# A change to a kernel

A Trainium2 kernel in Tile for eight cores. Each change is traced through the code before it is run; then its result is given, and at the end why.

## The inputs

From the reference program:

~~~python
D_MODEL = 1024
BATCH = 1
SEQ = 256
DEPTH = 2
RMS_EPS = 1e-6
ROPE_THETA = 500000.0
SSD_HEAD_DIM = 64
SSD_D_INNER = D_MODEL
SSD_HEADS = SSD_D_INNER // SSD_HEAD_DIM
SSD_GROUPS = 4
SSD_D_STATE = 128
SSD_CONV = 4
SSD_CHUNK = 256
SSD_CONV_DIM = SSD_D_INNER + 2 * SSD_GROUPS * SSD_D_STATE
DIL_PAIRS = ((128, 1), (512, 4), (2048, 16))
DIL_HEAD_DIM = 64
DIL_HEADS_PER_GROUP = 8
DIL_HEADS = DIL_HEADS_PER_GROUP * len(DIL_PAIRS)
DIL_QKV = DIL_HEADS * DIL_HEAD_DIM
DIL_OUT = DIL_HEADS_PER_GROUP * DIL_HEAD_DIM
MOBA_HEAD_DIM = 64
MOBA_WIDTH = D_MODEL
MOBA_HEADS = MOBA_WIDTH // MOBA_HEAD_DIM
MOBA_BLOCK = 256
MOBA_TOPK = 3
MOBA_Q_CHUNK = 16
EVEN_IN_SIZES = (SSD_D_INNER, SSD_CONV_DIM, SSD_HEADS, DIL_QKV, DIL_QKV, DIL_QKV, DIL_OUT)
EVEN_IN = sum(EVEN_IN_SIZES)
EVEN_MIX = SSD_D_INNER + DIL_OUT
ODD_IN = 4 * MOBA_WIDTH
N_EVEN = (DEPTH + 1) // 2
N_ODD = DEPTH // 2
kernel_name = "hybrid_ssd_dilated_moba_trunk"
~~~

The reference program's inputs, by name, type and shape, before any split over the cores:

~~~text
x: bfloat16 [1, 256, 1024]
even_norm_w: bfloat16 [1, 1024]
even_w_in: bfloat16 [1, 1024, 8208]
even_conv_w: bfloat16 [1, 2048, 4]
even_conv_b: bfloat16 [1, 2048]
even_dt_bias: bfloat16 [1, 16]
even_a_log: bfloat16 [1, 16]
even_d_skip: bfloat16 [1, 16]
even_ssd_norm_w: bfloat16 [1, 1024]
even_q_norm: bfloat16 [1, 64]
even_k_norm: bfloat16 [1, 64]
even_w_out: bfloat16 [1, 1536, 1024]
odd_norm_w: bfloat16 [1, 1024]
odd_w_in: bfloat16 [1, 1024, 4096]
odd_q_norm: bfloat16 [1, 64]
odd_k_norm: bfloat16 [1, 64]
odd_w_out: bfloat16 [1, 1024, 1024]
~~~

## The kernel

This version passes the check below.

~~~python
from contextlib import ExitStack
import ml_dtypes
import numpy as np
import concourse.bass as bass
from concourse import mybir
BF = mybir.dt.bfloat16
F32 = mybir.dt.float32
HF = mybir.dt.float16
ACT = mybir.ActivationFunctionType
ALU = mybir.AluOpType
AX = mybir.AxisListType
NEG = -1e30
EPS = 1e-6
def input_shard_spec():
    cores = ("core_a", "core_b", "hbm")
    return {
        "even_dt_bias": (None, cores),
        "even_a_log": (None, cores),
        "even_d_skip": (None, cores),
        "even_ssd_norm_w": (None, cores),
        "even_w_out": (None, None, cores),
        "odd_norm_w": (None, cores),
        "odd_w_out": (None, None, cores),
    }
def _tables():
    p = np.arange(128)[:, None]
    c = np.arange(128)[None, :]
    ident = (p == c).astype(np.float32)
    tri = (p <= c).astype(np.float32)
    ones = np.ones((128, 128), np.float32)
    strict = (p > c).astype(np.float32)
    fold = (p % 64 == c[:, 0:64]).astype(np.float32)
    mats = np.concatenate([ident, ones, tri, ones, tri, strict, fold], axis=1)
    d = p - c
    keep = [(d >= 0) & (d <= 63), (d >= 0) & (d <= 64), (d >= 0) & (d % 2 == 0),
            (d >= 0) & (d % 8 == 0), (d >= 1) & (d <= 64), d >= 0]
    masks = np.where(np.concatenate(keep, axis=1), 0.0, NEG).astype(np.float32)
    order = np.concatenate([2 * np.arange(128) + b for b in range(2)])
    inv = (500000.0 ** (-np.arange(8, dtype=np.float32) * 2.0 / 16)).astype(np.float32)
    rope = []
    for tok in (order, np.arange(256)):
        ang = tok.astype(np.float32)[:, None] * inv[None, :]
        co, si = np.cos(ang), np.sin(ang)
        cs = np.concatenate([co, co], axis=1).reshape(2, 128, 16)
        sn = np.concatenate([si, -si], axis=1).reshape(2, 128, 16)
        rope += [cs, sn]
    rope = np.stack(rope).transpose(2, 0, 1, 3).reshape(128, 128)
    return (
        mats.astype(np.float16),
        ident.astype(ml_dtypes.bfloat16),
        masks.astype(ml_dtypes.bfloat16),
        np.ascontiguousarray(rope.astype(np.float32)),
    )
def kernel(tc, ins, outs):
    nc = tc.nc
    mm = nc.tensor.matmul
    tp = nc.tensor.transpose
    V, S, G = nc.vector, nc.scalar, nc.gpsimd
    mats_np, identb_np, masks_np, rope_np = _tables()
    identb_d = nc.inline_tensor(identb_np, name="identb_tbl")
    mats_d = nc.inline_tensor(mats_np, name="mats_tbl")
    masks_d = nc.inline_tensor(masks_np, name="masks_tbl")
    rope_d = nc.inline_tensor(rope_np, name="rope_tbl")
    groups = [list(range(8))]
    AG = "R p f -> S p R f"
    with ExitStack() as ctx:
        cp = ctx.enter_context(tc.sbuf_pool(name="cp", bufs=1))
        wk = ctx.enter_context(tc.sbuf_pool(name="wk", bufs=1))
        ps = ctx.enter_context(tc.tile_pool(name="ps", bufs=5, space=bass.MemoryType.PSUM))
        pacc = ctx.enter_context(tc.tile_pool(name="pacc", bufs=1, space=bass.MemoryType.PSUM))
        def bank(shape, dt=F32):
            return ps.tile(shape, dt, tag="ps", name="ps")
        ss_all = wk.tile([128, 8, 2], F32, name="ss_all")
        y_all = [wk.tile([128, 8, 128], HF, name=f"y_all{a}") for a in range(2)]
        o_all = [wk.tile([64, 8, 128], HF, name=f"o_all{a}") for a in range(2)]
        h1_all = [wk.tile([128, 8, 128], HF, name=f"h1_all{a}") for a in range(2)]
        ss1_all = wk.tile([128, 8, 2], F32, name="ss1_all")
        o1_all = [wk.tile([128, 8, 128], HF, name=f"o1_all{a}") for a in range(2)]
        fin_all = [wk.tile([128, 8, 128], BF, name=f"fin_all{a}") for a in range(2)]
        identb = cp.tile([128, 128], BF, name="identb")
        x_sb = wk.tile([128, 2, 1024], BF, name="x_sb")
        xr = ins["x"][0].rearrange("(a p) d -> p a d", p=128)
        matA = cp.tile([128, 256], HF, name="matA")
        matB = cp.tile([128, 576], HF, name="matB")
        rowA = cp.tile([128, 6], BF, name="rowA")
        rowQ = cp.tile([128, 4, 64], BF, name="rowQ")
        colN = cp.tile([128, 2], BF, name="colN")
        cw = cp.tile([128, 3, 4], BF, name="cw")
        cb = cp.tile([128, 3, 128], BF, name="cb")
        G.memset(cb[:], 0.0)
        nc.sync.dma_start(out=x_sb[:, 0, :], in_=xr[:, 0, :])
        nc.scalar.dma_start(out=identb[:], in_=identb_d[:, :])
        nc.scalar.dma_start(out=x_sb[:, 1, :], in_=xr[:, 1, :])
        S.preload_act_table_set("natural_log_exp_and_others")
        nc.scalar.dma_start(out=matA[:], in_=mats_d[:, 0:256])
        ident = matA[:, 0:128]
        ones = matA[:, 128:256]
        tri = matB[:, 0:128]
        T01 = matB[:, 0:256]
        m01 = matB[:, 0:384]
        strict = matB[:, 384:512]
        fold = matB[:, 512:576]
        pid = nc.sync.partition_id()
        par = pid // 2
        gpid = nc.gpsimd.partition_id()
        gpar = gpid // 2
        def load(eng, name, shape, src, dt=BF, pool=cp):
            t = pool.tile(shape, dt, name=name)
            eng.dma_start(out=t[:], in_=src)
            return t
        nw0 = load(G, "nw0", [128, 8], ins["even_norm_w"][0].rearrange("(p k) -> p k", k=8))
        cwr, cbr = ins["even_conv_w"][0], ins["even_conv_b"]
        G.dma_start(out=cw[:, 0, :], in_=cwr[bass.ds(gpid * 128, 128), :])
        G.dma_start(out=cw[:, 1:3, :], in_=cwr[1024:2048, :].rearrange("(j c) k -> c j k", j=2)[bass.ds(gpar * 128, 128), :, :])
        G.dma_start(out=cb[0:1, 0, :], in_=cbr[:, bass.ds(gpid * 128, 128)])
        G.dma_start(out=cb[0:1, 1:3, :], in_=cbr[:, 1024:2048].rearrange("o (j c) -> o j c", j=2)[:, :, bass.ds(gpar * 128, 128)])
        w0 = ins["even_w_in"][0]
        w0r = w0.rearrange("(p k) f -> p k f", k=8)
        w0h = w0[:, 3088:8208].rearrange("(p k) (j f) -> p k j f", k=8, f=512)
        wh = wk.tile([128, 8, 10, 64], BF, name="wh")
        wxbc = wk.tile([128, 3, 8, 128], BF, name="wxbc")
        wdt = wk.tile([128, 8, 2], BF, name="wdt")
        wz = wk.tile([128, 8, 128], BF, name="wz")
        def load_head(j):
            nc.sync.dma_start(out=wh[:, :, j, :], in_=w0h[:, :, j, bass.ds(pid * 64, 64)])
        nc.sync.dma_start(out=wxbc[:, 0], in_=w0r[:, :, bass.ds(pid * 128 + 1024, 128)])
        nc.sync.dma_start(out=wdt[:], in_=w0r[:, :, bass.ds(pid * 2 + 3072, 2)])
        nc.sync.dma_start(out=rowA[:, 0:2], in_=ins["even_dt_bias"][0:1, :].broadcast_to([128, 2]))
        nc.sync.dma_start(out=rowA[:, 2:4], in_=ins["even_a_log"][0:1, :].broadcast_to([128, 2]))
        nc.sync.dma_start(out=wxbc[:, 1], in_=w0r[:, :, bass.ds(par * 128 + 2048, 128)])
        nc.sync.dma_start(out=rowA[:, 4:6], in_=ins["even_d_skip"][0:1, :].broadcast_to([128, 2]))
        nc.sync.dma_start(out=rowQ[:, 0, :], in_=ins["even_q_norm"][0:1, :].broadcast_to([128, 64]))
        nc.sync.dma_start(out=wxbc[:, 2], in_=w0r[:, :, bass.ds(par * 128 + 2560, 128)])
        nc.sync.dma_start(out=rowQ[:, 1, :], in_=ins["even_k_norm"][0:1, :].broadcast_to([128, 64]))
        rope = load(nc.sync, "rope", [128, 4, 2, 16], rope_d[:, :].rearrange("p (a b c) -> p a b c", a=4, b=2), dt=F32)
        load_head(0)
        nc.sync.dma_start(out=matB[:], in_=mats_d[:, 256:832])
        for j in range(1, 6):
            load_head(j)
        nc.sync.dma_start(out=wz[:], in_=w0r[:, :, bass.ds(pid * 128, 128)])
        for j in (9, 6, 7, 8):
            load_head(j)
        masks = load(nc.sync, "masks", [128, 768], masks_d[:, :])
        x_own = load(nc.sync, "x_own", [128, 2, 128], xr[:, :, bass.ds(pid * 128, 128)])
        w_o0 = ins["even_w_out"][0]
        wo0 = load(nc.sync, "wo0", [128, 8, 128], w_o0[0:1024, :].rearrange("(r p) f -> p r f", p=128))
        wo0o = load(nc.sync, "wo0o", [64, 8, 128], w_o0[1024:1536, :].rearrange("(r p) f -> p r f", p=64))
        w1 = wk.tile([128, 8, 4, 128], BF, name="w1")
        w1r = ins["odd_w_in"][0].rearrange("(r p) (j f) -> p r j f", p=128, f=1024)
        wo1 = cp.tile([128, 8, 128], BF, name="wo1")
        def load_w1(j, lo=0, hi=8):
            nc.sync.dma_start(out=w1[:, lo:hi, j, :], in_=w1r[:, lo:hi, j, bass.ds(pid * 128, 128)])
        nc.sync.dma_start(out=colN[:, 0:1], in_=ins["even_ssd_norm_w"].rearrange("o p -> p o"))
        nc.sync.dma_start(out=colN[:, 1:2], in_=ins["odd_norm_w"].rearrange("o p -> p o"))
        for i, n in enumerate(("odd_q_norm", "odd_k_norm")):
            nc.sync.dma_start(out=rowQ[:, 2 + i, :], in_=ins[n][0:1, :].broadcast_to([128, 64]))
        load_w1(0, 0, 4)
        cc = ctx.enter_context(
            tc.collective(
                replica_groups=groups,
                shared_outs=[ss_all[:], ss1_all[:]]
                + [t[:] for t in y_all + o_all + h1_all + o1_all + fin_all],
                sems=12,
            )
        )
        sems = list(cc.sems)
        def gather(i, dst, src, pat=AG):
            inc = cc.remote_dma_broadcast_einops(dst, src, remote_sem=sems[i], repeat=pat)
            cc.wait_inc(sems[i], inc, acquire=[dst])
        raw = wk.tile([128, 3, 259], HF, name="raw")
        qz = wk.tile([128, 2, 256], HF, name="qz")
        qz1 = wk.tile([128, 2, 256], HF, name="qz1")
        wrm = cp.tile([128, 512], BF, name="wrm")
        nhalf = cp.tile([128, 6], F32, name="nhalf")
        V.memset(wrm[:], 0.0)
        V.memset(nhalf[:], -0.5)
        V.memset(raw[:, :, 0:3], 0.0)
        V.memset(qz[:], 0.0)
        V.memset(qz1[:], 0.0)
        q2T = wk.tile([128, 256], HF, name="q2T")
        V.memset(q2T[:], 0.0)
        vs = wk.tile([128, 2, 3, 65], HF, name="vs")
        v1 = wk.tile([128, 2, 2, 65], HF, name="v1")
        G.memset(vs[:], 1.0)
        G.memset(v1[:], 1.0)
        xaT = pacc.tile([128, 512], F32, tag="xaT", name="xaT")
        nw0f = cp.tile([128, 8], F32, name="nw0f")
        identf = cp.tile([128, 128], F32, name="identf")
        E = mybir.EngineType
        ctx.enter_context(tc.manual_schedule(engines={E.PE, E.DVE, E.Activation, E.Pool}))
        def warm(n, cols=512, t=xaT):
            for _ in range(n):
                mm(t[:, 0:cols], wrm[:, 0:128], wrm[:, 0:cols], start=True, stop=True)
        class Norm:
            def __init__(self, name, src, tables, sq=None):
                self.src = src
                self.n = n = src.shape[1]
                self.w = n
                self.cwt, self.swt = [t.rearrange("p a h e -> p (a h) e") for t in tables]
                self.sq = sq or wk.tile([128, n, 65], F32, name=f"sq{name}")
                self.ssq = wk.tile([128, self.w], F32, name=f"ssq{name}")
                self.rs = wk.tile([128, self.w], F32, name=f"rs{name}")
                self.ra = wk.tile([128, n, 16], F32, name=f"ra{name}")
                self.rb = wk.tile([128, n, 16], F32, name=f"rb{name}")
                self.rc = wk.tile([128, n, 16], F32, name=f"rc{name}")
                self.out = wk.tile([128, n, 64], HF, name=f"qn{name}")
            def square(self):
                S.activation(self.sq[:, :, 0:64], self.src, ACT.Square, scale=0.125)
            def turn(self):
                V.tensor_tensor(self.ra[:], self.src[:, :, 0:16], self.cwt, ALU.mult)
                V.tensor_tensor(self.rb[:], self.src[:, :, 0:16], self.swt, ALU.mult)
            def total(self):
                V.tensor_reduce(self.ssq[:, 0:self.n], self.sq[:], AX.X, ALU.add)
            def floor(self, eng, ms):
                eng.tensor_scalar(self.sq[:, :, 64], ms, EPS, None, ALU.mult)
            def scale(self):
                G.tensor_tensor(self.rs[:], self.ssq[:], nhalf[:, 0:self.w], ALU.pow)
            def join(self, eng=G):
                eng.tensor_tensor(self.rc[:, :, 0:8], self.ra[:, :, 0:8], self.rb[:, :, 8:16], ALU.add)
                eng.tensor_tensor(self.rc[:, :, 8:16], self.ra[:, :, 8:16], self.rb[:, :, 0:8], ALU.add)
            def finish(self):
                n = self.n
                V.tensor_tensor(self.out[:, :, 16:64], self.src[:, :, 16:64], self.rs[:, 0:n].unsqueeze(2).broadcast_to([128, n, 48]), ALU.mult)
                V.tensor_tensor(self.out[:, :, 0:16], self.rc[:], self.rs[:, 0:n].unsqueeze(2).broadcast_to([128, n, 16]), ALU.mult)
        ss0 = wk.tile([128, 2], F32, name="ss0")
        junk = wk.tile([128, 2, 1024], BF, name="junk")
        hT = wk.tile([128, 8, 256], HF, name="hT")
        pT = [bank([128, 2, 256], BF) for _ in range(4)]
        warm(6)
        for a in range(2):
            S.activation(junk[:, a, :], x_sb[:, a, :], ACT.Square, accum_out=ss0[:, a:a + 1])
            xv = x_sb[:, a, :].rearrange("t (p k) -> t k p", k=8)
            for k in range(8):
                tp(pT[k // 2][:, k % 2, 128 * a:128 * a + 128], xv[:, k, :], identb[:])
        V.tensor_copy(identf[:], identb[:])
        V.tensor_copy(nw0f[:], nw0[:])
        msr = wk.tile([128, 2, 2], F32, name="msr")
        ms0, r0 = msr[:, 0, :], msr[:, 1, :]
        rdiag = wk.tile([128, 2, 128], HF, name="rdiag")
        warm(6)
        def evac_h(k, eng):
            if eng is S:
                S.activation(hT[:, k, :], pT[k // 2][:, k % 2, :], ACT.Copy, scale=nw0f[:, k:k + 1])
            else:
                V.tensor_scalar(hT[:, k, :], pT[k // 2][:, k % 2, :], nw0f[:, k:k + 1], None, ALU.mult)
        evac_h(0, V)
        V.tensor_scalar(ms0, ss0[:], 1.0 / 1024, EPS, ALU.mult, ALU.add)
        evac_h(7, S)
        S.activation(r0, ms0, ACT.Ln)
        S.activation(r0, r0, ACT.Exp, scale=-0.5)
        evac_h(6, S)
        for k in (1, 2, 3, 4, 5):
            evac_h(k, V)
        for a in range(2):
            V.tensor_scalar(rdiag[:, a, :], ident, r0[:, a:a + 1], None, ALU.mult)
        hTp = hT[:].rearrange("p k (m b) -> p k b m", b=2)
        cwf = cp.tile([128, 3, 4], F32, name="cwf")
        V.tensor_copy(cwf[:], cw[:])
        diag = wk.tile([128, 3, 4, 128], HF, name="diag")
        for k in range(4):
            V.tensor_scalar(diag[:, 0, k, :], ident, cwf[:, 0, k:k + 1], None, ALU.mult)
            G.tensor_scalar(diag[:, 2, k, :], ident, cwf[:, 2, k:k + 1], None, ALU.mult)
        pxs = [bank([128, 1, 256])]
        def project_x(lo, hi):
            for k in range(lo, hi):
                mm(pxs[0][:, 0, :], wxbc[:, 0, k, :], hT[:, k, :], start=k == 0, stop=k == 7)
        project_x(0, 4)
        R0b = wk.tile([128, 256], F32, name="R0b")
        pR = bank([128, 256])
        mm(pR[:], ones, rdiag[:].rearrange("p a c -> p (a c)"), start=True, stop=True)
        S.copy(R0b[:], pR[:])
        pperm = bank([128, 2, 2])
        idv = identf[:].rearrange("p (m b) -> p b m", b=2)
        for a in range(2):
            for b in range(2):
                mm(pperm[64 * a:64 * a + 64, b, :], idv[:, b], msr[:, :, a], start=True, stop=True)
        pms = wk.tile([128, 2, 2], F32, name="pms")
        S.copy(pms[:], pperm[:])
        project_x(4, 8)
        pdt = bank([128, 2, 2])
        for a in range(2):
            for k in range(8):
                mm(pdt[:, a, :], hT[:, k, 128 * a:128 * a + 128], wdt[:, k, :], start=k == 0, stop=k == 7)
        bca = cp.tile([128, 6], F32, name="bca")
        V.tensor_copy(bca[:], rowA[:])
        V.tensor_tensor(raw[:, 0, 3:259], pxs[0][:, 0, :], R0b[:], ALU.mult)
        dtb = bca[:, 0:2]
        aneg = wk.tile([128, 2], F32, name="aneg")
        S.activation(aneg[:], bca[:, 2:4], ACT.Exp)
        dv = wk.tile([128, 2, 2], F32, name="dv")
        for a in range(2):
            V.scalar_tensor_tensor(dv[:, a, :], pdt[:, a, :], r0[:, a:a + 1], dtb, ALU.mult, ALU.add)
        dab = wk.tile([128, 4], F32, name="dab")
        dvf = dv[:].rearrange("p a h -> p (a h)")
        V.scalar_tensor_tensor(dab[:], dvf, -1.0, dvf, ALU.mult, ALU.max)
        S.activation(dab[:], dab[:], ACT.Exp, scale=-1.0)
        S.activation(dab[:], dab[:], ACT.Ln, bias=1.0)
        S.preload_act_table_set("exp_and_others")
        for k in range(4):
            V.tensor_scalar(diag[:, 1, k, :], ident, cwf[:, 1, k:k + 1], None, ALU.mult)
        dts = wk.tile([128, 2, 2], F32, name="dts")
        dtsf = dts[:].rearrange("p a h -> p (a h)")
        V.scalar_tensor_tensor(dtsf, dvf, 0.0, dab[:], ALU.max, ALU.add)
        av = wk.tile([128, 2, 2], F32, name="av")
        V.scalar_tensor_tensor(av[:], dts[:], -1.0, aneg[:].unsqueeze(1).broadcast_to([128, 2, 2]), ALU.mult, ALU.mult)
        av16 = wk.tile([128, 2, 2], HF, name="av16")
        G.tensor_copy(av16[:], av[:])
        dth = wk.tile([128, 2, 2], F32, name="dth")
        G.tensor_scalar(dth[:].rearrange("p a h -> p (a h)"), dtsf, 0.125, None, ALU.mult)
        rh = wk.tile([128, 4], F32, name="rh")
        r0h = rh[:, 0:2]
        G.tensor_scalar(r0h, r0, 0.5, None, ALU.mult)
        G.tensor_scalar(rh[:, 2:4], pms[:, :, 1], 0.5, None, ALU.mult)
        sqs = [wk.tile([128, 6, 65], F32, name=f"sq{n}0") for n in "qk"]
        for t in sqs:
            G.tensor_scalar(t[:, :, 64].rearrange("p (b h) -> p b h", b=2), pms[:, :, 0].unsqueeze(2).broadcast_to([128, 2, 3]), EPS, None, ALU.mult)
        def rope_tables(l, nh):
            cwt = cp.tile([128, 2, 2, nh, 16], F32, name=f"cwt{l}")
            swt = cp.tile([128, 2, 2, nh, 16], F32, name=f"swt{l}")
            w32 = cp.tile([128, 2, 16], F32, name=f"w32{l}")
            G.tensor_scalar(w32[:, 0, :], rowQ[:, 2 * l, 0:16], 0.125, None, ALU.mult)
            G.tensor_copy(w32[:, 1, :], rowQ[:, 2 * l + 1, 0:16])
            for u in range(2):
                for v in range(2):
                    n, b = (u, v) if l == 0 else (v, u)
                    for i, t in enumerate((cwt, swt)):
                        G.tensor_tensor(t[:, u, v],
                                        rope[:, 2 * l + i, b, :].unsqueeze(1).broadcast_to([128, nh, 16]),
                                        w32[:, n, :].unsqueeze(1).broadcast_to([128, nh, 16]), ALU.mult)
            wq = cp.tile([128, 1], F32, name=f"wq{l}")
            qk = cp.tile([128, 64], F32, name=f"qk{l}")
            G.tensor_tensor(qk[:], rowQ[:, 2 * l, :], rowQ[:, 2 * l + 1, :], ALU.mult)
            G.memset(qk[:, 0:16], 8.0)
            return cwt, swt, wq, qk
        def col_weight(wq, qk):
            junkw = wk.tile([128, 64], F32, name="junkw")
            V.tensor_tensor_reduce(out=junkw[:], in0=qk[:], in1=fold, op0=ALU.mult, op1=ALU.add,
                                   scale=0.125, scalar=0.0, accum_out=wq[:])
        ddiag = wk.tile([128, 128], HF, name="ddiag")
        for h in range(2):
            hs = slice(64 * h, 64 * h + 64)
            G.tensor_scalar(ddiag[:, hs], ident[:, hs], bca[:, 4 + h:5 + h], 0.5, ALU.mult, ALU.mult)
        cwt0, swt0, wq0, qk0 = rope_tables(0, 3)
        colf = cp.tile([128, 2], F32, name="colf")
        snw, nw1 = colf[:, 0:1], colf[:, 1:2]
        pxs.append(bank([128, 2, 256]))
        for k in range(8):
            mm(pxs[1][:, 0, :], wxbc[:, 1, k, :], hT[:, k, :], start=k == 0, stop=k == 7)
        for k in range(8):
            mm(pxs[1][:, 1, :], wxbc[:, 2, k, :], hT[:, k, :], start=k == 0, stop=k == 7)
        act = wk.tile([128, 3, 256], HF, name="act")
        thc = wk.tile([128, 3, 256], F32, name="thc")
        onesr = ones.unsqueeze(1).broadcast_to([128, 2, 128])
        def conv_bias(pc, j, jj):
            mm(pc[:, jj, :], cb[:, j, :], onesr, start=jj == 0, stop=False)
        def conv_mm(pc, j, jj, last):
            for k in range(4):
                mm(pc[:, jj, :], diag[:, j, k, :], raw[:, j, k:k + 256], start=False, stop=last and k == 3)
        V.tensor_tensor(raw[:, 1, 3:259], pxs[1][:, 0, :], R0b[:], ALU.mult)
        V.tensor_tensor(raw[:, 2, 3:259], pxs[1][:, 1, :], R0b[:], ALU.mult)
        pcx = bank([128, 1, 256])
        conv_bias(pcx, 0, 0)
        conv_mm(pcx, 0, 0, True)
        S.activation(thc[:, 0:1, :], pcx[:], ACT.Tanh, scale=0.5)
        pcb2 = bank([128, 2, 256])
        conv_bias(pcb2, 1, 0)
        conv_bias(pcb2, 2, 1)
        conv_mm(pcb2, 1, 0, False)
        conv_mm(pcb2, 2, 1, True)
        S.activation(thc[:, 1:3, :], pcb2[:], ACT.Tanh, scale=0.5)
        xsT, BT, CT = act[:, 0, :], act[:, 1, :], act[:, 2, :]
        V.scalar_tensor_tensor(act[:, 0:1, :], thc[:, 0:1, :], 1.0, pcx[:], ALU.add, ALU.mult)
        Ls = []
        for h in range(2):
            L = wk.tile([128, 2, 128], HF, name=f"L{h}")
            V.tensor_scalar(L[:, 0, :], strict, av[:, 0, h:h + 1], None, ALU.mult)
            V.tensor_scalar(L[:, 1, :], strict, av[:, 1, h:h + 1], None, ALU.mult)
            Ls.append(L)
        def project(t, n, b):
            for k in range(8):
                mm(t[:, 3 * b:3 * b + 3, :], hTp[:, k, b], wh[:, k, 3 * n:3 * n + 3, :], start=k == 0, stop=k == 7)
        pq = bank([128, 6, 64])
        for b in range(2):
            project(pq, 0, b)
        nq = Norm("q0", pq[:], (cwt0[:, 0], swt0[:, 0]), sqs[0])
        nq.square()
        V.scalar_tensor_tensor(act[:, 1:3, :], thc[:, 1:3, :], 1.0, pcb2[:], ALU.add, ALU.mult)
        nq.total()
        nq.scale()
        nq.turn()
        col_weight(wq0, qk0)
        nq.join(V)
        pxt = bank([128, 2, 128], HF)
        for a in range(2):
            tp(pxt[:, a, :], xsT[:, 128 * a:128 * a + 128], ident)
        pcb = bank([128, 384])
        mm(pcb[:, 0:256], BT[:, 0:128], CT, start=True, stop=False)
        mm(pcb[:, 256:384], BT[:, 128:256], CT[:, 128:256], start=False, stop=True)
        xdt = wk.tile([128, 2, 2, 64], HF, name="xdt")
        V.tensor_tensor(xdt[:], pxt[:].rearrange("p a (h e) -> p a h e", h=2), dth[:].unsqueeze(3).broadcast_to([128, 2, 2, 64]), ALU.mult)
        cbm = wk.tile([128, 384], HF, name="cbm")
        V.tensor_tensor(cbm[:], pcb[:], m01, ALU.mult)
        M, Es = [], []
        for h in range(2):
            L = Ls[h]
            pd = pacc.tile([128, 384], F32, tag=f"psc{h}", name=f"pd{h}")
            mm(pd[:, 0:256], L[:, 0, :], T01, start=True, stop=False)
            mm(pd[:, 128:256], av16[:, 1, h:h + 1].broadcast_to([128, 128]), tri, start=False, stop=False)
            mm(pd[:, 256:384], L[:, 1, :], tri, start=False, stop=True)
            e = wk.tile([128, 384], HF, name=f"E{h}")
            S.activation(e[:], pd[:], ACT.Exp)
            Es.append(e)
        pk = bank([128, 6, 64])
        for b in range(2):
            project(pk, 1, b)
        nk = Norm("k0", pk[:], (cwt0[:, 1], swt0[:, 1]), sqs[1])
        nk.square()
        for h in range(2):
            m = wk.tile([128, 384], HF, name=f"M{h}")
            V.tensor_tensor(m[:], cbm[:], Es[h][:], ALU.mult)
            M.append(m)
        nk.total()
        nk.scale()
        nq.finish()
        pz = bank([128, 2, 128])
        for a in range(2):
            for k in range(8):
                mm(pz[:, a, :], hT[:, k, 128 * a:128 * a + 128], wz[:, k, :], start=k == 0, stop=k == 7)
        thz = wk.tile([128, 2, 128], F32, name="thz")
        for a in range(2):
            S.activation(thz[:, a, :], pz[:, a, :], ACT.Tanh, scale=r0h[:, a:a + 1])
        py = bank([128, 2, 128])
        for a in range(2):
            mm(py[:, a, :], xsT[:, 128 * a:128 * a + 128], ddiag[:], start=True, stop=False)
            for h in range(2):
                hs = slice(64 * h, 64 * h + 64)
                mm(py[:, a, hs], M[h][:, 128 * a:128 * a + 128], xdt[:, 0, h, :], start=False, stop=a == 0 and h == 1)
                if a == 1:
                    mm(py[:, a, hs], M[h][:, 256:384], xdt[:, 1, h, :], start=False, stop=h == 1)
        sz = wk.tile([128, 2, 128], F32, name="sz")
        V.scalar_tensor_tensor(sz[:], thz[:], 1.0, pz[:], ALU.add, ALU.mult)
        nk.turn()
        nk.join()
        pqT = bank([128, 256], HF)
        p2T = pacc.tile([128, 2, 256], HF, tag="xaT", name="p2T")
        k01T = wk.tile([128, 256], HF, name="k01T")
        k2T = wk.tile([128, 256], HF, name="k2T")
        def transposed(nrm, dst01, dst2):
            for b in range(2):
                ts = slice(128 * b, 128 * b + 128)
                tp(dst01[:, ts], nrm.out[:, 3 * b:3 * b + 2, :].rearrange("p h e -> p (h e)"), ident)
                tp(dst2[:, ts], nrm.out[:, 3 * b + 1:3 * b + 3, :].rearrange("p h e -> p (h e)"), ident)
        pvs = [bank([128, 4, 64])]
        def project_v(b, lo, hi):
            for k in range(lo, hi):
                mm(pvs[b][:], hTp[:, k, b], wh[:, k, 6:10, :], start=k == 0, stop=k == 7)
        project_v(0, 0, 4)
        transposed(nq, pqT[:], p2T[:, 0, :])
        S.activation(q2T[64:128, :], p2T[64:128, 0, :], ACT.Copy, scale=wq0[64:128, :])
        project_v(0, 4, 8)
        pvs.append(bank([128, 4, 64]))
        project_v(1, 0, 2)
        nk.finish()
        V.tensor_scalar(qz[0:64, 0, :], pqT[0:64, :], wq0[0:64, :], None, ALU.mult)
        V.tensor_scalar(qz[64:128, 1, :], pqT[64:128, :], wq0[64:128, :], None, ALU.mult)
        pkT = bank([128, 256], HF)
        transposed(nk, pkT[:], p2T[:, 1, :])
        project_v(1, 2, 5)
        S.copy(k01T[:], pkT[:])
        yg = wk.tile([128, 2, 128], F32, name="yg")
        ssy = wk.tile([128, 2], F32, name="ssy")
        for a in range(2):
            V.scalar_tensor_tensor(yg[:, a, :], py[:, a, :], r0[:, a:a + 1], sz[:, a, :], ALU.mult, ALU.mult)
            S.activation(junk[:, a, 0:128], yg[:, a, :], ACT.Square, accum_out=ssy[:, a:a + 1])
        G.tensor_copy(w1[0:1, 4, 0, 0:1], yg[0:1, 1, 0:1])
        G.tensor_copy(w1[0:1, 0, 1, 0:1], yg[0:1, 1, 0:1])
        V.tensor_copy(k2T[:], p2T[:, 1, :])
        gather(0, ss_all[:], ssy[:])
        load_w1(0, 4, 8)
        load_w1(1)
        sg = wk.tile([128, 2, 64], F32, name="sg")
        thg = wk.tile([128, 2, 64], F32, name="thg")
        def evac_v(b):
            S.activation(vs[:, b, :, 0:64], pvs[b][:, 0:3, :], ACT.Copy, scale=pms[:, b, 1:2])
            S.activation(thg[:, b, :], pvs[b][:, 3, :], ACT.Tanh, scale=rh[:, 2 + b:3 + b])
        evac_v(0)
        nmb = wk.tile([128, 2], BF, name="nmb")
        yn = wk.tile([128, 2, 128], HF, name="yn")
        yT = wk.tile([128, 256], HF, name="yT")
        ident4 = identb[:].unsqueeze(1).broadcast_to([128, 4, 128])
        pscs, psTs, PTs = [], [], []
        junkm = wk.tile([128, 512], BF, name="junkm")
        nmf = wk.tile([128, 2], F32, name="nmf")
        def masked(b):
            psT = bank([128, 4, 128])
            for j, m in enumerate(((1, 4, 2, 3), (0, 1, 2, 3))[b]):
                mm(psT[:, j, :], masks[:, 128 * m:128 * m + 128], identb[:], start=j == 0, stop=False)
            psTs.append(psT)
        def scores(b):
            ts = slice(128 * b, 128 * b + 128)
            psc = pacc.tile([128, 512], F32, tag=f"psc{b}", name=f"psc{b}")
            order = ((0, 3, 1, 2), (0, 1, 2, 3))[b]
            for i, j in enumerate(order):
                k = (k01T[:, 0:128], k01T[:, 128:256], k01T[:, ts], k2T[:, ts])[i]
                q = (qz[:, 0, ts], qz[:, 0, ts], qz[:, 1, ts], q2T[:, ts])[i]
                mm(psc[:, 128 * j:128 * j + 128], q, k, start=i == 0, stop=i == 3)
            pscs.append(psc)
        def scores_t(b):
            ts = slice(128 * b, 128 * b + 128)
            ks = (k01T[:, 0:128], k01T[:, 128:256], k01T[:, ts], k2T[:, ts])
            qs = (qz[:, 0, ts], qz[:, 0, ts], qz[:, 1, ts], q2T[:, ts])
            for j in range(4):
                mm(psTs[b][:, j, :], ks[j], qs[j], start=False, stop=False)
        def soft(b):
            mm(psTs[b][:], nmb[:, b:b + 1].broadcast_to([128, 128]), ident4, start=False, stop=True)
            PT = wk.tile([128, 4, 128], HF, name=f"PT{b}")
            S.activation(PT[:], psTs[b][:], ACT.Exp)
            PTs.append(PT)
        scores(0)
        scores(1)
        project_v(1, 5, 8)
        evac_v(1)
        masked(0)
        scores_t(0)
        for b in range(2):
            mlo = 128 * (1 - b)
            V.tensor_tensor_reduce(out=junkm[:], in0=pscs[b][:], in1=masks[:, mlo:mlo + 512], op0=ALU.add, op1=ALU.min,
                                   scale=-1.0, scalar=3e38, accum_out=nmb[:, b:b + 1])
            if b == 0:
                ssg = wk.tile([128, 2], F32, name="ssg")
                G.tensor_tensor(ssg[:], ss_all[:, bass.ds(gpar * 2, 1), :], ss_all[:, bass.ds(gpar * 2 + 1, 1), :], ALU.add)
                G.tensor_scalar(ssg[:], ssg[:], 1.0 / 256, 4 * EPS, ALU.mult, ALU.add)
                rho = wk.tile([128, 2], F32, name="rho")
                G.tensor_tensor(rho[:], ssg[:], nhalf[:, 0:2], ALU.pow)
                G.tensor_copy(colf[:], colN[:])
        V.scalar_tensor_tensor(sg[:, 0, :], thg[:, 0, :], 1.0, pvs[0][:, 3, :], ALU.add, ALU.mult)
        G.tensor_scalar(sg[:, 0, :], sg[:, 0, :], rh[:, 2:3], None, ALU.mult)
        for a in range(2):
            V.tensor_scalar(yn[:, a, :], yg[:, a, :], rho[:, a:a + 1], None, ALU.mult)
        soft(0)
        masked(1)
        scores_t(1)
        soft(1)
        V.scalar_tensor_tensor(sg[:, 1, :], thg[:, 1, :], 1.0, pvs[1][:, 3, :], ALU.add, ALU.mult)
        pyT = bank([128, 2, 128], HF)
        for a in range(2):
            tp(pyT[:, a, :], yn[:, a, :], ident)
        oT = wk.tile([64, 256], HF, name="oT")
        oTv = oT[:].rearrange("p (m b) -> p b m", b=2)
        rden = wk.tile([128, 2], F32, name="rden")
        og = wk.tile([128, 2, 64], HF, name="og")
        xaV = pacc.tile([128, 512], F32, tag="xaT", name="xaV")
        pos = []
        for b in range(2):
            PT = PTs[b]
            po = bank([128, 65])
            pos.append(po)
            mm(po[:], PT[:, 0, :], vs[:, 0, 0, :], start=True, stop=False)
            mm(po[:], PT[:, 1, :], vs[:, 1, 0, :], start=False, stop=False)
            mm(po[:], PT[:, 2, :], vs[:, b, 1, :], start=False, stop=False)
            mm(po[:], PT[:, 3, :], vs[:, b, 2, :], start=False, stop=True)
        V.tensor_scalar(yT[:], pyT[:].rearrange("p a t -> p (a t)"), snw, None, ALU.mult)
        for a in range(2):
            gather(1 + 9 * a, y_all[a][:], yT[:, 128 * a:128 * a + 128])
        G.tensor_scalar(sg[:, 1, :], sg[:, 1, :], rh[:, 3:4], None, ALU.mult)
        xa = [pacc.tile([128, 128], F32, tag=f"psc{a}", name=f"xa{a}")[:] for a in range(2)]
        xTs = [bank([128, 128])[:] for _ in range(2)]
        for a in range(2):
            ts = slice(128 * a, 128 * a + 128)
            mm(xTs[a], x_own[:, a, :], identb[:], start=True, stop=False)
            mm(xa[a], identb[:], x_own[:, a, :], start=True, stop=False)
        poTs = []
        for b in range(2):
            V.reciprocal(rden[:, b:b + 1], pos[b][:, 64:65])
            V.scalar_tensor_tensor(og[:, b, :], pos[b][:, 0:64], rden[:, b:b + 1], sg[:, b, :], ALU.mult, ALU.mult)
            poT = bank([64, 128], HF)
            tp(poT[:], og[:, b, :], ident)
            poTs.append(poT)
        for b in range(2):
            V.tensor_copy(oTv[:, b], poTs[b][:])
        warm(1, 512, xaV)
        V.memset(w1[0:1, 0, 2, 0:1], 0.0)
        for a in range(2):
            gather(2 + 9 * a, o_all[a][:], oT[:, 128 * a:128 * a + 128])
        load_w1(2)
        cwt1, swt1, wq1, qk1 = rope_tables(1, 2)
        for a in range(2):
            ts = slice(128 * a, 128 * a + 128)
            for r in range(8):
                mm(xTs[a], wo0[:, r, :], y_all[a][:, r, :], start=False, stop=False)
        h1T = wk.tile([128, 256], HF, name="h1T")
        sq1 = wk.tile([128, 256], HF, name="sq1")
        pss = bank([128, 2])
        for a in range(2):
            ts = slice(128 * a, 128 * a + 128)
            for r in range(8):
                mm(xTs[a], wo0o[:, r, :], o_all[a][:, r, :], start=False, stop=r == 7)
            V.tensor_scalar(h1T[:, ts], xTs[a], nw1, None, ALU.mult)
            S.activation(sq1[:, ts], xTs[a], ACT.Square)
            gather(3 + a, h1_all[a][:], h1T[:, ts])
        def add_l0(a, part):
            src, w = ((y_all, wo0), (o_all, wo0o))[part]
            for r in range(8):
                mm(xa[a], src[a][:, r, :], w[:, r, :], start=False, stop=False)
        add_l0(0, 0)
        for a in range(2):
            ts = slice(128 * a, 128 * a + 128)
            mm(pss[:, a:a + 1], sq1[:, ts], ones[:, 0:1], start=True, stop=True)
        warm(2, 512, xaV)
        col_weight(wq1, qk1)
        ss1 = wk.tile([128, 2], F32, name="ss1")
        V.tensor_copy(ss1[:], pss[:])
        V.tensor_copy(w1[0:1, 0, 3, 0:1], ss1[0:1, 0:1])
        V.tensor_copy(wo1[0:1, 0, 0:1], ss1[0:1, 0:1])
        gather(5, ss1_all[:], ss1[:])
        load_w1(3)
        nc.sync.dma_start(out=wo1[:], in_=ins["odd_w_out"][0].rearrange("(r p) f -> p r f", p=128))
        kT1 = wk.tile([128, 256], HF, name="kT1")
        norms, pvg, thgs, sg1 = [], [], [], []
        sqs1 = [wk.tile([128, 4, 65], F32, name=f"sq1{a}") for a in range(2)]
        r1 = wk.tile([128, 2], F32, name="r1")
        r1h = wk.tile([128, 2], F32, name="r1h")
        ms1 = wk.tile([128, 2], F32, name="ms1")
        for a in range(2):
            p1 = bank([128, 4, 64])
            for r in range(8):
                mm(p1[:].rearrange("p (j h) e -> p j (h e)", j=2), h1_all[a][:, r, :], w1[:, r, 0:2], start=r == 0, stop=r == 7)
            norms.append(Norm(f"1{a}", p1[:], (cwt1[:, a], swt1[:, a]), sqs1[a]))
            norms[a].square()
            if a == 0:
                V.tensor_reduce(ms1[:], ss1_all[:].rearrange("p r a -> p a r"), AX.X, ALU.add)
                V.tensor_scalar(ms1[:], ms1[:], 1.0 / 1024, EPS, ALU.mult, ALU.add)
                for c in range(2):
                    V.tensor_scalar(sqs1[c][:, :, 64], ms1[:, c:c + 1].broadcast_to([128, 4]), EPS, None, ALU.mult)
                G.tensor_tensor(r1[:], ms1[:], nhalf[:, 0:2], ALU.pow)
                G.tensor_scalar(r1h[:], r1[:], 0.5, None, ALU.mult)
            norms[a].total()
            norms[a].scale()
            if a == 0:
                norms[0].turn()
                norms[0].join(V)
        norms[0].finish()
        norms[1].turn()
        norms[1].join(V)
        norms[1].finish()
        qT0 = pacc.tile([128, 2, 128], HF, tag="xaT", name="qT0")
        gs = wk.tile([128, 2, 128], F32, name="gs")
        def turned(a):
            ts = slice(128 * a, 128 * a + 128)
            qn = norms[a].out
            if a == 0:
                qT, kT = qT0[:, 0, :], qT0[:, 1, :]
            else:
                qT, kT = bank([128, 128], HF)[:], bank([128, 128], HF)[:]
            tp(qT, qn[:, 0:2, :].rearrange("p h e -> p (h e)"), ident)
            tp(kT, qn[:, 2:4, :].rearrange("p h e -> p (h e)"), ident)
            S.copy(kT1[:, ts], kT)
            if a == 0:
                S.activation(qz1[0:64, 0, ts], qT[0:64, :], ACT.Copy, scale=wq1[0:64, :])
                S.activation(qz1[64:128, 1, ts], qT[64:128, :], ACT.Copy, scale=wq1[64:128, :])
            else:
                V.tensor_scalar(qz1[0:64, 0, ts], qT[0:64, :], wq1[0:64, :], None, ALU.mult)
                V.tensor_scalar(qz1[64:128, 1, ts], qT[64:128, :], wq1[64:128, :], None, ALU.mult)
        pv1 = bank([128, 2, 128])
        for a in range(2):
            for r in range(8):
                mm(pv1[:, a, :], h1_all[a][:, r, :], w1[:, r, 2], start=r == 0, stop=r == 7)
        pg1 = bank([128, 2, 128])
        def project_g(a):
            for r in range(8):
                mm(pg1[:, a, :], h1_all[a][:, r, :], w1[:, r, 3], start=r == 0, stop=r == 7)
        def evac_v1(a):
            S.activation(v1[:, a, :, 0:64], pv1[:, a, :].rearrange("p (h e) -> p h e", h=2), ACT.Copy, scale=r1[:, a:a + 1])
        def gate1(a):
            thg = wk.tile([128, 128], F32, name=f"thg1{a}")
            S.activation(thg[:], pg1[:, a, :], ACT.Tanh, scale=r1h[:, a:a + 1])
            S.activation(gs[:, a, :], pg1[:, a, :], ACT.Copy, scale=r1h[:, a:a + 1])
            sgt = wk.tile([128, 2, 64], F32, name=f"sg1{a}")
            sgf = sgt[:].rearrange("p h e -> p (h e)")
            G.tensor_tensor(sgf, thg[:], gs[:, a, :], ALU.mult)
            G.tensor_tensor(sgf, sgf, gs[:, a, :], ALU.add)
            sg1.append(sgt)
        evac_v1(0)
        project_g(0)
        pscs, psTs, PT1 = [], [], []
        nm1 = wk.tile([128, 2, 2], BF, name="nm1")
        diag1 = masks[:, 640:768]
        def masked1(a, t):
            n = a + 1
            ps1 = bank([128, 2, n, 128])
            for h in range(2):
                args = (identb[:], diag1) if t == 0 else (diag1, identb[:])
                mm(ps1[:, h, a, :], *args, start=h == 0, stop=False)
            (pscs, psTs)[t].append(ps1)
        def scores1(a, t):
            ts = slice(128 * a, 128 * a + 128)
            for h in range(2):
                for j in range(a + 1):
                    q, k = qz1[:, h, ts], kT1[:, 128 * j:128 * j + 128]
                    if t == 0:
                        mm(pscs[a][:, h, j, :], q, k, start=False, stop=h == 1 and j == a)
                    else:
                        mm(psTs[a][:, h, j, :], k, q, start=False, stop=False)
        def soft1(a):
            n = a + 1
            for h in range(2):
                mm(psTs[a][:, h], nm1[:, a, h:h + 1].broadcast_to([128, 128]),
                   identb[:].unsqueeze(1).broadcast_to([128, n, 128]), start=False, stop=h == 1)
            PT = wk.tile([128, 2, n, 128], HF, name=f"PT1{a}")
            S.activation(PT[:], psTs[a][:], ACT.Exp)
            PT1.append(PT)
        o1T = wk.tile([128, 256], HF, name="o1T")
        def mix1(a):
            n = a + 1
            po = bank([128, 2, 65])
            for h in range(2):
                for j in range(n):
                    mm(po[:, h, :], PT1[a][:, h, j, :], v1[:, j, h, :], start=j == 0, stop=j == a)
            rden = wk.tile([128, 2], F32, name=f"rden1{a}")
            V.reciprocal(rden[:], po[:, :, 64])
            og = wk.tile([128, 2, 64], HF, name=f"og1{a}")
            for h in range(2):
                V.scalar_tensor_tensor(og[:, h, :], po[:, h, 0:64], rden[:, h:h + 1], sg1[a][:, h, :], ALU.mult, ALU.mult)
            return og
        def send1(a, og):
            ts = slice(128 * a, 128 * a + 128)
            poT = bank([128, 128], HF)
            tp(poT[:], og[:].rearrange("p h e -> p (h e)"), ident)
            (S.copy if a == 0 else V.tensor_copy)(o1T[:, ts], poT[:])
            gather(6 + a, o1_all[a][:], o1T[:, ts])
        turned(0)
        evac_v1(1)
        project_g(1)
        masked1(0, 0)
        turned(1)
        scores1(0, 0)
        masked1(1, 0)
        add_l0(0, 1)
        scores1(1, 0)
        gate1(0)
        gate1(1)
        masked1(0, 1)
        scores1(0, 1)
        for a in range(2):
            V.tensor_reduce(nm1[:, a, :], pscs[a][:].rearrange("p h j c -> p h (j c)"), AX.X, ALU.max, negate=True)
        soft1(0)
        masked1(1, 1)
        scores1(1, 1)
        soft1(1)
        og0 = mix1(0)
        add_l0(1, 0)
        og1 = mix1(1)
        send1(0, og0)
        add_l0(1, 1)
        send1(1, og1)
        xaW = pacc.tile([128, 512], F32, tag="xaT", name="xaW")
        for _ in range(4):
            mm(xaW[:], wrm[:, 0:128], wrm[:], start=True, stop=True)
        fin = wk.tile([128, 2, 128], BF, name="fin")
        for a in range(2):
            for r in range(8):
                mm(xa[a], o1_all[a][:, r, :], wo1[:, r, :], start=False, stop=r == 7)
            V.tensor_copy(fin[:, a, :], xa[a])
            gather(8 + a, fin_all[a][:], fin[:, a, :])
            (nc.sync, nc.scalar)[a].dma_start(out=outs[0][0, 128 * a:128 * a + 128, :], in_=fin_all[a][:].rearrange("p r d -> p (r d)"))
~~~

## The check

Each version is built for the chip and then run in the instruction-level simulator with its race detector on. The run must end, and the outputs must be finite and agree with the reference within bounds. A version can fail by a data race, a semaphore race, a deadlock, NaN or inf, wrong values, a read of memory that it has not written, or a refusal by the build. The simulator fills memory that was never written with NaN and refuses most reads of bytes that still belong to an earlier tile. Tile gives a tile its slot at its first write; tiles of one tag take their slots in the order in which the code first writes them, while other ready work may be reordered; a deadlock over slots is found when the kernel is built.

## Change 1, to the kernel above

~~~diff
--- before.py
+++ after.py
@@ -177,6 +177,8 @@
         V.memset(raw[:, :, 0:3], 0.0)
         V.memset(qz[:], 0.0)
         V.memset(qz1[:], 0.0)
+        yg = wk.tile([128, 2, 129], F32, name="yg")
+        V.memset(yg[:, :, 128], 16.0 * (2 * EPS) ** 0.5)
         q2T = wk.tile([128, 256], HF, name="q2T")
         V.memset(q2T[:], 0.0)
         vs = wk.tile([128, 2, 3, 65], HF, name="vs")
@@ -314,24 +316,28 @@
         sqs = [wk.tile([128, 6, 65], F32, name=f"sq{n}0") for n in "qk"]
         for t in sqs:
             G.tensor_scalar(t[:, :, 64].rearrange("p (b h) -> p b h", b=2), pms[:, :, 0].unsqueeze(2).broadcast_to([128, 2, 3]), EPS, None, ALU.mult)
-        def rope_tables(l, nh):
-            cwt = cp.tile([128, 2, 2, nh, 16], F32, name=f"cwt{l}")
-            swt = cp.tile([128, 2, 2, nh, 16], F32, name=f"swt{l}")
+        def rope_weights(l):
             w32 = cp.tile([128, 2, 16], F32, name=f"w32{l}")
             G.tensor_scalar(w32[:, 0, :], rowQ[:, 2 * l, 0:16], 0.125, None, ALU.mult)
             G.tensor_copy(w32[:, 1, :], rowQ[:, 2 * l + 1, 0:16])
-            for u in range(2):
-                for v in range(2):
-                    n, b = (u, v) if l == 0 else (v, u)
-                    for i, t in enumerate((cwt, swt)):
-                        G.tensor_tensor(t[:, u, v],
-                                        rope[:, 2 * l + i, b, :].unsqueeze(1).broadcast_to([128, nh, 16]),
-                                        w32[:, n, :].unsqueeze(1).broadcast_to([128, nh, 16]), ALU.mult)
+            return w32
+        def rope_tables(l, nh, w32):
+            cwt = cp.tile([128, 2, 2, nh, 16], F32, name=f"cwt{l}")
+            swt = cp.tile([128, 2, 2, nh, 16], F32, name=f"swt{l}")
+            return cwt, swt
+        def rope_fill(l, nh, w32, cwt, swt, u):
+            for v in range(2):
+                n, b = (u, v) if l == 0 else (v, u)
+                for i, t in enumerate((cwt, swt)):
+                    G.tensor_tensor(t[:, u, v],
+                                    rope[:, 2 * l + i, b, :].unsqueeze(1).broadcast_to([128, nh, 16]),
+                                    w32[:, n, :].unsqueeze(1).broadcast_to([128, nh, 16]), ALU.mult)
+        def rope_columns(l):
             wq = cp.tile([128, 1], F32, name=f"wq{l}")
             qk = cp.tile([128, 64], F32, name=f"qk{l}")
             G.tensor_tensor(qk[:], rowQ[:, 2 * l, :], rowQ[:, 2 * l + 1, :], ALU.mult)
             G.memset(qk[:, 0:16], 8.0)
-            return cwt, swt, wq, qk
+            return wq, qk
         def col_weight(wq, qk):
             junkw = wk.tile([128, 64], F32, name="junkw")
             V.tensor_tensor_reduce(out=junkw[:], in0=qk[:], in1=fold, op0=ALU.mult, op1=ALU.add,
@@ -340,7 +346,11 @@
         for h in range(2):
             hs = slice(64 * h, 64 * h + 64)
             G.tensor_scalar(ddiag[:, hs], ident[:, hs], bca[:, 4 + h:5 + h], 0.5, ALU.mult, ALU.mult)
-        cwt0, swt0, wq0, qk0 = rope_tables(0, 3)
+        w320 = rope_weights(0)
+        cwt0, swt0 = rope_tables(0, 3, w320)
+        for u in range(2):
+            rope_fill(0, 3, w320, cwt0, swt0, u)
+        wq0, qk0 = rope_columns(0)
         colf = cp.tile([128, 2], F32, name="colf")
         snw, nw1 = colf[:, 0:1], colf[:, 1:2]
         pxs.append(bank([128, 2, 256]))
@@ -467,11 +477,10 @@
         transposed(nk, pkT[:], p2T[:, 1, :])
         project_v(1, 2, 5)
         S.copy(k01T[:], pkT[:])
-        yg = wk.tile([128, 2, 128], F32, name="yg")
         ssy = wk.tile([128, 2], F32, name="ssy")
         for a in range(2):
-            V.scalar_tensor_tensor(yg[:, a, :], py[:, a, :], r0[:, a:a + 1], sz[:, a, :], ALU.mult, ALU.mult)
-            S.activation(junk[:, a, 0:128], yg[:, a, :], ACT.Square, accum_out=ssy[:, a:a + 1])
+            V.scalar_tensor_tensor(yg[:, a, 0:128], py[:, a, :], r0[:, a:a + 1], sz[:, a, :], ALU.mult, ALU.mult)
+            S.activation(junk[:, a, 0:129], yg[:, a, :], ACT.Square, scale=1.0 / 16, accum_out=ssy[:, a:a + 1])
         G.tensor_copy(w1[0:1, 4, 0, 0:1], yg[0:1, 1, 0:1])
         G.tensor_copy(w1[0:1, 0, 1, 0:1], yg[0:1, 1, 0:1])
         V.tensor_copy(k2T[:], p2T[:, 1, :])
@@ -528,15 +537,16 @@
                                    scale=-1.0, scalar=3e38, accum_out=nmb[:, b:b + 1])
             if b == 0:
                 ssg = wk.tile([128, 2], F32, name="ssg")
-                G.tensor_tensor(ssg[:], ss_all[:, bass.ds(gpar * 2, 1), :], ss_all[:, bass.ds(gpar * 2 + 1, 1), :], ALU.add)
-                G.tensor_scalar(ssg[:], ssg[:], 1.0 / 256, 4 * EPS, ALU.mult, ALU.add)
+                G.tensor_tensor(ssg[:].unsqueeze(1), ss_all[:, bass.ds(gpar * 2, 1), :], ss_all[:, bass.ds(gpar * 2 + 1, 1), :], ALU.add)
                 rho = wk.tile([128, 2], F32, name="rho")
                 G.tensor_tensor(rho[:], ssg[:], nhalf[:, 0:2], ALU.pow)
                 G.tensor_copy(colf[:], colN[:])
         V.scalar_tensor_tensor(sg[:, 0, :], thg[:, 0, :], 1.0, pvs[0][:, 3, :], ALU.add, ALU.mult)
         G.tensor_scalar(sg[:, 0, :], sg[:, 0, :], rh[:, 2:3], None, ALU.mult)
         for a in range(2):
-            V.tensor_scalar(yn[:, a, :], yg[:, a, :], rho[:, a:a + 1], None, ALU.mult)
+            V.tensor_scalar(yn[:, a, :], yg[:, a, 0:128], rho[:, a:a + 1], None, ALU.mult)
+        w321 = rope_weights(1)
+        cwt1, swt1 = rope_tables(1, 2, w321)
         soft(0)
         masked(1)
         scores_t(1)
@@ -559,8 +569,8 @@
             mm(po[:], PT[:, 1, :], vs[:, 1, 0, :], start=False, stop=False)
             mm(po[:], PT[:, 2, :], vs[:, b, 1, :], start=False, stop=False)
             mm(po[:], PT[:, 3, :], vs[:, b, 2, :], start=False, stop=True)
-        V.tensor_scalar(yT[:], pyT[:].rearrange("p a t -> p (a t)"), snw, None, ALU.mult)
-        for a in range(2):
+        for a in range(2):
+            V.tensor_scalar(yT[:, 128 * a:128 * a + 128], pyT[:, a, :], snw, None, ALU.mult)
             gather(1 + 9 * a, y_all[a][:], yT[:, 128 * a:128 * a + 128])
         G.tensor_scalar(sg[:, 1, :], sg[:, 1, :], rh[:, 3:4], None, ALU.mult)
         xa = [pacc.tile([128, 128], F32, tag=f"psc{a}", name=f"xa{a}")[:] for a in range(2)]
@@ -569,21 +579,23 @@
             ts = slice(128 * a, 128 * a + 128)
             mm(xTs[a], x_own[:, a, :], identb[:], start=True, stop=False)
             mm(xa[a], identb[:], x_own[:, a, :], start=True, stop=False)
+        for b in range(2):
+            V.reciprocal(rden[:, b:b + 1], pos[b][:, 64:65])
         poTs = []
         for b in range(2):
-            V.reciprocal(rden[:, b:b + 1], pos[b][:, 64:65])
             V.scalar_tensor_tensor(og[:, b, :], pos[b][:, 0:64], rden[:, b:b + 1], sg[:, b, :], ALU.mult, ALU.mult)
             poT = bank([64, 128], HF)
             tp(poT[:], og[:, b, :], ident)
             poTs.append(poT)
         for b in range(2):
-            V.tensor_copy(oTv[:, b], poTs[b][:])
+            (S.copy if b == 0 else V.tensor_copy)(oTv[:, b], poTs[b][:])
         warm(1, 512, xaV)
         V.memset(w1[0:1, 0, 2, 0:1], 0.0)
         for a in range(2):
             gather(2 + 9 * a, o_all[a][:], oT[:, 128 * a:128 * a + 128])
         load_w1(2)
-        cwt1, swt1, wq1, qk1 = rope_tables(1, 2)
+        for u in range(2):
+            rope_fill(1, 2, w321, cwt1, swt1, u)
         for a in range(2):
             ts = slice(128 * a, 128 * a + 128)
             for r in range(8):
@@ -607,12 +619,13 @@
             ts = slice(128 * a, 128 * a + 128)
             mm(pss[:, a:a + 1], sq1[:, ts], ones[:, 0:1], start=True, stop=True)
         warm(2, 512, xaV)
-        col_weight(wq1, qk1)
         ss1 = wk.tile([128, 2], F32, name="ss1")
         V.tensor_copy(ss1[:], pss[:])
         V.tensor_copy(w1[0:1, 0, 3, 0:1], ss1[0:1, 0:1])
         V.tensor_copy(wo1[0:1, 0, 0:1], ss1[0:1, 0:1])
         gather(5, ss1_all[:], ss1[:])
+        wq1, qk1 = rope_columns(1)
+        col_weight(wq1, qk1)
         load_w1(3)
         nc.sync.dma_start(out=wo1[:], in_=ins["odd_w_out"][0].rearrange("(r p) f -> p r f", p=128))
         kT1 = wk.tile([128, 256], HF, name="kT1")
@@ -633,10 +646,10 @@
                 for c in range(2):
                     V.tensor_scalar(sqs1[c][:, :, 64], ms1[:, c:c + 1].broadcast_to([128, 4]), EPS, None, ALU.mult)
                 G.tensor_tensor(r1[:], ms1[:], nhalf[:, 0:2], ALU.pow)
-                G.tensor_scalar(r1h[:], r1[:], 0.5, None, ALU.mult)
             norms[a].total()
             norms[a].scale()
             if a == 0:
+                G.tensor_scalar(r1h[:], r1[:], 0.5, None, ALU.mult)
                 norms[0].turn()
                 norms[0].join(V)
         norms[0].finish()
@@ -735,7 +748,6 @@
         turned(1)
         scores1(0, 0)
         masked1(1, 0)
-        add_l0(0, 1)
         scores1(1, 0)
         gate1(0)
         gate1(1)
@@ -747,6 +759,7 @@
         masked1(1, 1)
         scores1(1, 1)
         soft1(1)
+        add_l0(0, 1)
         og0 = mix1(0)
         add_l0(1, 0)
         og1 = mix1(1)
~~~

### Trace

1. The hunks, in order.
 - H1: `yg` is allocated before the manual schedule as `[128, 2, 129]` F32, and `V.memset` writes column 128.
 - H2: `rope_tables` is cut into `rope_weights`, `rope_tables` (allocation only), `rope_fill` and `rope_columns`. Tiles `w32`, `cwt`, `swt`, `wq`, `qk`.
 - H3: the layer-0 calls of these pieces.
 - H4: the old `yg` goes; the gated product writes `yg[:, a, 0:128]`; Square reads 129 columns with scale 1/16.
 - H5: `ssg` sum with `unsqueeze(1)`; the scale and epsilon instruction is removed; `yn` reads `yg[:, a, 0:128]`; `rope_weights(1)` and the layer-1 allocation are placed here.
 - H6: `yT` is made in two halves, each before its gather.
 - H7: both reciprocals go ahead of the `og` loop; `oTv[:, 0]` is copied by ScalarE; `rope_fill(1, ...)` takes the old place of `rope_tables(1, 2)`.
 - H8: `rope_columns(1)` and `col_weight(wq1, qk1)` come after `gather(5, ...)`.
 - H9: `r1h` comes after `norms[0].scale()`.
 - H10: `add_l0(0, 1)` moves behind `soft1(1)`.

2. Values of H1, H4 and H5. Do the moved epsilon and divisor give the same `rho`? Before: (s_even + s_odd)/256 + 4·EPS. Now each core accumulates the sum over 128 columns of (yg/16)², which is s/256, plus (16·sqrt(2·EPS)/16)² = 2·EPS from column 128. The sum of two cores is (s_even + s_odd)/256 + 4·EPS. The value is the same. The ScalarE page gives ACTIVATE as `func(scale * in + bias)`, so the scale is applied before the square.

3. Written bytes of `yg`. The Square reads `yg[:, a, :]`, columns 0 to 128. Columns 0..127 come from the `V.scalar_tensor_tensor` one line above, for a=0 and a=1. Column 128 of both a comes from `V.memset(yg[:, :, 128], ...)`, whose slice covers both. Later writes stop at 128, so the constant is not overwritten. The output `junk[:, a, 0:129]` has 129 columns, inside 1024, and `junk` has no reader. The other readers, `yg[0:1, 1, 0:1]` and `yg[:, a, 0:128]`, stay in the product's columns. Growth is 8 bytes per partition.

4. The `ssg` operand. `ssg[:].unsqueeze(1)` is `[128, 1, 2]`, and each input `ss_all[:, bass.ds(gpar * 2, 1), :]` is `[128, 1, 2]`. The shapes agree better than before. Everything is in SBUF, so the engine's lack of PSUM access does not matter. `rho` then reads `ssg` on the same engine, each core on its own partitions, so the cross-core warning of the GPSIMD page does not apply.

5. Rope pieces. For l=0: `rope_weights(0)`, allocation, u=0 and u=1 fills, then `rope_columns(0)`. Each fill does v=0,1 and both tables, so 8 writes, as the old double loop did. For l=1, (n, b) = (v, u): all four u,v pairs are filled by the loop over u. `cwt1` and `swt1` are allocated without a write and get slots at the first fill. Are they filled before `Norm("1a", ...)` reads them? The fills stand after `load_w1(2)`, and the Norms come later. `w321` is written before `soft(0)`, from `rowQ[:, 2]` and `rowQ[:, 3]`, loaded by the sync loop over `odd_q_norm`, `odd_k_norm` ahead of the collective. No name is left without a writer.

6. `wq1` and `qk1` after `gather(5, ...)`. Can VectorE wait on GpSimd while GpSimd waits on VectorE? The gather's source is `ss1`, written by `V.tensor_copy(ss1[:], pss[:])`, which stands before `col_weight` in VectorE's order. If the gather's wait sits on GpSimd, it needs only the peers' gather, and each peer issues that before its own `col_weight`. Then `qk1` is made, and `col_weight` runs. `wq1` is first read in `turned(0)`, later in program order. No cycle.

7. H6 halves. `yT[:, 0:128]` from `pyT[:, 0, :]` and `yT[:, 128:256]` from `pyT[:, 1, :]` cover the old 256. Gather 1 reads only the first half while VectorE writes the second: disjoint bytes. Semaphores 1 and 10 are unchanged, below 12. `snw` comes from `G.tensor_copy(colf[:], colN[:])`, which is earlier.

8. H7 slots in tag `ps`, five buffers. First writes run `pyT`, `po0`, `po1`, `xTs[0]`, `xTs[1]`, `poT0`, `poT1`, the same order as before. `poT0` needs `pyT`'s slot, freed by the two `yT` writes. `poT1` needs `po0`'s, freed by the first `og` product. VectorE now runs reciprocal 0, reciprocal 1, og 0, og 1. Reciprocal 1 waits for the `po1` matmuls, which TensorE issues before the `xTs` seeds and before both transposes. The waits run one way only, so the build finds no cycle here.

9. The split copy. Do `S.copy(oTv[:, 0], ...)` and `V.tensor_copy(oTv[:, 1], ...)` collide? The view is `p (m b) -> p b m`, so b=0 takes even fp16 elements and b=1 odd ones: bytes 4m..4m+1 and 4m+2..4m+3. The bytes are disjoint, though the two engines share each 4-byte word. The whole-word replacement that the Trainium skill describes on its PSUM page is for PSUM writes; `oT` is in SBUF. For SBUF, that page's neighbour reports ScalarE bf16 and VectorE uint16 writes that change nothing else, though not two engines writing one word together. If Tile treats the interleaved ranges as overlapping it merely orders the pair. The sources `poTs[0]` and `poTs[1]` are separate tiles and hence separate banks, so no collision. ScalarE may read fp16 from PSUM at any element-aligned address. Both gathers of `oT` come after both copies and depend on both engines through the tile.

10. The marker `V.memset(w1[0:1, 0, 2, 0:1], 0.0)` still stands before `load_w1(2)`, and the load overwrites it whole. It sets only timing.

11. H9. `r1h` reads `r1` on GpSimd after `rs` is made; its first reader is `gate1(0)`, much later. GpSimd does not wait for anything in `turn` or `join(V)` to make it, so nothing is circular.

12. H10. Is `xa[0]`'s accumulation still complete? Start comes from the `x_own` seed, then `add_l0(0, 0)`, then `add_l0(0, 1)` after `soft1(1)`, then the `wo1` matmuls with stop at r=7. `xa[0]` owns the `psc0` bank; the softmax scores of layer 1 live in tag `ps`, so no `first_mm` clears its bits in between. `add_l0` allocates nothing, so the slot order of `ps` is untouched. `o_all[0]` was acquired by gather 2 long before, and the layer-0 sum is the same set of 16 matmuls.

13. Weighing. Every moved read has its writer ahead of it, the algebra of `rho` is unchanged, and the waits form no cycle. The riskiest new access is the pair of interleaved 2-byte writes into `oT` from two engines, closed by the disjoint elements of `oTv = oT[:].rearrange("p (m b) -> p b m", b=2)`. A small doubt stays there, since the two engines' order is not visible in the code. The forecast is a pass.

Verdict before the run: it passes the check (chance of passing: 88 in 100).

### Result

The version passed the check.

## Why change 1 passed

A near version was refused by the build:

~~~text
ValueError: I-615: Engine Pool is invalid for TensorScalarPtr instruction. Must be DVE. A scalar_tensor_tensor runs only on the Vector engine (DVE), and the compiler refuses the program. Use nc.vector.scalar_tensor_tensor
~~~

From that version to this one:

~~~diff
--- before.py
+++ after.py
@@ -178,4 +178,6 @@
         V.memset(qz[:], 0.0)
         V.memset(qz1[:], 0.0)
+        yg = wk.tile([128, 2, 129], F32, name="yg")
+        V.memset(yg[:, :, 128], 16.0 * (2 * EPS) ** 0.5)
         q2T = wk.tile([128, 256], HF, name="q2T")
         V.memset(q2T[:], 0.0)
@@ -476,9 +478,8 @@
         project_v(1, 2, 5)
         S.copy(k01T[:], pkT[:])
-        yg = wk.tile([128, 2, 128], F32, name="yg")
         ssy = wk.tile([128, 2], F32, name="ssy")
         for a in range(2):
-            V.scalar_tensor_tensor(yg[:, a, :], py[:, a, :], r0[:, a:a + 1], sz[:, a, :], ALU.mult, ALU.mult)
-            S.activation(junk[:, a, 0:128], yg[:, a, :], ACT.Square, scale=1.0 / 16, accum_out=ssy[:, a:a + 1])
+            V.scalar_tensor_tensor(yg[:, a, 0:128], py[:, a, :], r0[:, a:a + 1], sz[:, a, :], ALU.mult, ALU.mult)
+            S.activation(junk[:, a, 0:129], yg[:, a, :], ACT.Square, scale=1.0 / 16, accum_out=ssy[:, a:a + 1])
         G.tensor_copy(w1[0:1, 4, 0, 0:1], yg[0:1, 1, 0:1])
         G.tensor_copy(w1[0:1, 0, 1, 0:1], yg[0:1, 1, 0:1])
@@ -537,5 +538,5 @@
             if b == 0:
                 ssg = wk.tile([128, 2], F32, name="ssg")
-                G.scalar_tensor_tensor(ssg[:].unsqueeze(1), ss_all[:, bass.ds(gpar * 2, 1), :], 4 * EPS, ss_all[:, bass.ds(gpar * 2 + 1, 1), :], ALU.add, ALU.add)
+                G.tensor_tensor(ssg[:].unsqueeze(1), ss_all[:, bass.ds(gpar * 2, 1), :], ss_all[:, bass.ds(gpar * 2 + 1, 1), :], ALU.add)
                 rho = wk.tile([128, 2], F32, name="rho")
                 G.tensor_tensor(rho[:], ssg[:], nhalf[:, 0:2], ALU.pow)
@@ -544,5 +545,5 @@
         G.tensor_scalar(sg[:, 0, :], sg[:, 0, :], rh[:, 2:3], None, ALU.mult)
         for a in range(2):
-            V.tensor_scalar(yn[:, a, :], yg[:, a, :], rho[:, a:a + 1], None, ALU.mult)
+            V.tensor_scalar(yn[:, a, :], yg[:, a, 0:128], rho[:, a:a + 1], None, ALU.mult)
         w321 = rope_weights(1)
         cwt1, swt1 = rope_tables(1, 2, w321)
~~~

The riskiest place is where the group epsilon enters `rho`. The earlier kernel added it in `G.tensor_scalar(ssg[:], ssg[:], 1.0 / 256, 4 * EPS, ...)`; this change drops that instruction and must supply both constants elsewhere.

The near version folded `4 * EPS` into the sum as `G.scalar_tensor_tensor(...)`. The build refused it: "Engine Pool is invalid for TensorScalarPtr instruction. Must be DVE". Only that line of the differing ones puts a scalar_tensor_tensor on Pool, so the message ties to it. The rule comes from the message.

Here the sum is a plain `G.tensor_tensor` add, an operation the GPSIMD page describes on that engine. The epsilon comes from `V.memset(yg[:, :, 128], 16.0 * (2 * EPS) ** 0.5)`: with `scale=1.0 / 16` applied before Square, column 128 adds 2·EPS to each core's `ssy`, so two cores give (s + s')/256 + 4·EPS, the old value. The product writes only `yg[:, a, 0:128]`, so the constant survives, and `yn` reads only those 128 columns.

The gather still pushes `ssy`; the Pool reads of `ss_all` wait because that buffer is in `acquire=[dst]`, although `cc.wait_inc` itself holds no engine.

The trace in hindsight. The forecast was right. Steps 2 to 4 decided it: the algebra, the bytes of column 128 and the Pool add. Step 4 checked shapes and memory but did not say why a tensor_tensor is legal on Pool, which is what the near version turned on.

Step 8's slot count holds: with five slots, the fifth tile before `poT1` is `po0`, whose last reader is the first `og` product.

Step 6's conditional "If the gather's wait sits on GpSimd" was a guess; the wait executes nothing by default and later users of `ss1_all` wait. The pass settles step 9's doubt for the simulator; on the chip it is not run.

To carry over. When a change folds a constant into another instruction, check that the new instruction is one its engine accepts, and recompute the result where the constant now enters, including that no later write covers it.
